# A change to a kernel

A Trainium2 kernel in raw Bass. Each change is traced through the code before it is run; then its result is given, and at the end why.

## The inputs

From the reference program:

~~~python
D_MODEL = 1024
BATCH = 1
SEQ = 1024
DEPTH = 1
DEC_BATCH = 1
DEC_SEQ = 32
PAST_LEN = 128
CHUNK = 64
D_POOL = 512
N_POOL_GROUPS = 4
POOL_GROUP = D_POOL // N_POOL_GROUPS
POOL_WINDOWS = (2, 4, 8, 16)
POOL_HIST = max(POOL_WINDOWS) - 1
D_CONV = 512
CONV_WIDTH = 31
CONV_HIST = CONV_WIDTH - 1
N_EXPERT_GROUPS = 4
EXPERTS_PER_GROUP = 8
TOP_K_INNER = 2
D_EXPERT = 256
IN_COLS = D_POOL + 2 * D_CONV + 2 * D_MODEL
RMS_EPS = 1e-6
LN_EPS = 1e-5
kernel_name = "gated_pool_conformer_hiermoe_stream"
_drawn_inputs = setup_inputs
def setup_inputs(seed: int = 0) -> dict:
    key = jax.random.key(seed)
    ks = jax.random.split(key, 24)
    n = lambda k, s, sc: jax.random.normal(k, s, jnp.float32) * sc
    G, E, F = N_EXPERT_GROUPS, EXPERTS_PER_GROUP, D_EXPERT
    return {
        'x_prompt': n(ks[0], (BATCH, SEQ, D_MODEL), 1.0),
        'x_sample': n(ks[1], (DEC_BATCH, DEC_SEQ, D_MODEL), 1.0),
        'state_pool': n(ks[2], (DEPTH, DEC_BATCH, POOL_HIST, D_POOL), 1.0),
        'state_conv': n(ks[3], (DEPTH, DEC_BATCH, CONV_HIST, D_CONV), 0.5),
        'g_mix': 1.0 + n(ks[4], (DEPTH, D_MODEL), 0.05),
        'w_in': n(ks[5], (DEPTH, D_MODEL, IN_COLS), D_MODEL ** -0.5),
        'w_pool_grp': n(ks[6], (DEPTH, N_POOL_GROUPS, POOL_GROUP, POOL_GROUP), POOL_GROUP ** -0.5),
        'pool_scale': 1.0 + n(ks[7], (DEPTH, D_POOL), 0.1),
        'w_pool_out': n(ks[8], (DEPTH, D_POOL, D_MODEL), D_POOL ** -0.5),
        'w_dw': n(ks[9], (DEPTH, CONV_WIDTH, D_CONV), CONV_WIDTH ** -0.5),
        'b_dw': n(ks[10], (DEPTH, D_CONV), 0.02),
        'ln_g': 1.0 + n(ks[11], (DEPTH, D_CONV), 0.05),
        'ln_b': n(ks[12], (DEPTH, D_CONV), 0.02),
        'w_conv_out': n(ks[13], (DEPTH, D_CONV, D_MODEL), D_CONV ** -0.5),
        'w_out': n(ks[14], (DEPTH, D_MODEL, D_MODEL), D_MODEL ** -0.5),
        'g_ffn': 1.0 + n(ks[15], (DEPTH, D_MODEL), 0.05),
        'w_rg': n(ks[16], (DEPTH, D_MODEL, G), D_MODEL ** -0.5),
        'b_rg': n(ks[17], (DEPTH, G), 0.01),
        'w_re': n(ks[18], (DEPTH, D_MODEL, G * E), D_MODEL ** -0.5),
        'b_re': n(ks[19], (DEPTH, G * E), 0.01),
        'w_gate': n(ks[20], (DEPTH, G, E, D_MODEL, F), D_MODEL ** -0.5),
        'w_up': n(ks[21], (DEPTH, G, E, D_MODEL, F), D_MODEL ** -0.5),
        'w_down': n(ks[22], (DEPTH, G, E, F, D_MODEL), F ** -0.5),
        'g_final': 1.0 + n(ks[23], (D_MODEL,), 0.05),
    }
def setup_inputs(seed=0):
    import zlib
    import numpy as np
    out = dict(_drawn_inputs(seed))
    spreads = {}
    factors = {'ln_b': 4.574, 'b_re': 3.455, 'b_rg': 5.94}
    for name, (base, spread) in spreads.items():
        noise = np.random.default_rng([zlib.crc32(name.encode()), seed]).standard_normal(out[name].shape)
        drawn = base * np.exp(spread * noise) if base else spread * noise
        out[name] = __import__('jax').numpy.asarray(drawn.astype(out[name].dtype))
    for name, factor in factors.items():
        out[name] = (out[name] * factor).astype(out[name].dtype)
    return out
~~~

## The kernel

This version passes the check below. Parts that the changes do not touch are left out, as marked.

~~~python
from contextlib import ExitStack
import concourse.bass as bass
from concourse import mybir
ACT = mybir.ActivationFunctionType
ALU = mybir.AluOpType
AX = mybir.AxisListType
F32 = mybir.dt.float32
F32R = mybir.dt.float32r
BF16 = mybir.dt.bfloat16
U32 = mybir.dt.uint32
I32 = mybir.dt.int32
P = 128
D = 1024
KD = D // P
SEQ = 1024
DEC = 32
LN_W = 272
T = SEQ + DEC
TILES = (T + P - 1) // P
LAST = T - (TILES - 1) * P
XS, XN = 4, 3
CH = T // 3
CHUNKS = 3
D_POOL = 512
D_CONV = 512
GR = D_POOL // P
PH = 15
CW = 31
HIST = CW - 1
UW = PH + SEQ + PH + DEC
VW = HIST + SEQ + HIST + DEC
CWID = SEQ + HIST + DEC
G = 4
E = 8
GE = G * E
F = 256
KF = F // P
NR = G + GE
CAP = 104
PASSES = (T + CAP - 1) // CAP
NOWHERE = 1.0e6
WB = 4
RMS_EPS = 1e-6
LN_EPS = 1e-5
def build(nc, I, O):
    with ExitStack() as ctx:
        def sem(name):
            return ctx.enter_context(nc.semaphore(name))
        cursor = [16512]
        def region(nbytes):
            o = cursor[0]
            cursor[0] += (nbytes + 31) // 32 * 32
            assert cursor[0] <= 229344, cursor
            return o
        def at(name, shape, dt, offset):
            return nc.alloc_sbuf_tensor_at(name, shape, dt, offset=offset)
        def small(name, shape, dt=F32):
            n = 4
            for s in shape[1:]:
                n *= s
            return at(name, shape, dt, region(n))
        HT = KD * T
        r_h = region((2 * HT + P - DEC) * 4)
        r_m = region(max(KD * T, TILES * D) * 4)
        r_uv = region(GR * (UW + VW) * 4)
        r_yp = region(2 * GR * T * 4)
        r_w = region(6 * KD * P * 4)
        r_s = region(2 * T * 4)
# ... lines 69 to 72 left out
        U = at("U", [P, GR, UW], F32, r_m)
        C = at("C", [P, GR, CWID], F32, r_uv)
        V = at("V", [P, GR, VW], F32, r_uv + GR * UW * 4)
# ... lines 76 to 81 left out
        W_AT = [(r_w + s * 4096, r_w + 12288 + s * 4096) for s in range(3)] + [(r_x, r_s + 4096)]
# ... lines 83 to 100 left out
        M = at("M", [P, KD, T], F32, r_m)
        x1 = at("x1", [P, TILES, D], F32, r_m)
        S = at("S", [P, 2, T], F32, r_s)
# ... lines 104 to 107 left out
        WO_AT = [[r_yp + q * 2 * T * 4 for q in range(4)], [r_uv + q * 8192 for q in range(4)]]
# ... lines 109 to 114 left out
        ident = small("ident", [P, P])
# ... lines 116 to 120 left out
        sumsq = small("sumsq", [P, TILES])
        rstd = small("rstd", [P, TILES])
        eps_rms = small("eps_rms", [P, 1])
# ... lines 124 to 128 left out
        L = at("L", [P, TILES, NR], F32, r_w + 21792)
        squares2 = at("squares2", [P, D], F32, r_s + 4096)
        cur = [r_wo]
        def const(name, shape, dt=F32, start=None):
            if start is not None:
                cur[0] = start
            n = 2 if dt is BF16 else 4
            for v in shape[1:]:
                n *= v
            o = cur[0]
            cur[0] += (n + 31) // 32 * 32
            return at(name, shape, dt, o)
# ... lines 141 to 160 left out
        den = const("den", N9)
# ... lines 162 to 174 left out
        A = const("A", [P, TILES, GE], BF16)
# ... lines 176 to 180 left out
        X = at("X", [P, 4, D], F32, r_h + 49152)
        Y = [at(f"Y{u}", [P, D], F32, o) for u, o in enumerate((r_uv + 24576, r_uv + 28672, r_s + 4352, r_wo))]
        XT = at("XT", [P, 2, KD, P], F32, r_yp + 24576)
        where = at("where", [P, 2, TILES, CAP], BF16, r_yp + 24576)
        sg = at("sg", [P, 2, KF, P], F32, r_w)
        AT_hi = at("AT_hi", [P, 2, KF, P], F32R, r_w + 2048)
        AT_lo = at("AT_lo", [P, 2, KF, P], F32R, r_w + 4096)
        AT = at("AT", [P, KF, P], F32, r_w + 6144)
        wdn_hi = [at("wdn_hi0", [P, D], F32R, r_w + 20480), at("wdn_hi1", [P, D], F32R, r_w + 12288)]
        end_hi = [at(f"end_hi{c}", [P, D], F32R, r_h + 49152 + c * 4096) for c in range(KF)]
        wdn_lo = [at(f"wdn_lo{u}", [P, KF, D], F32R, w_off[u] + 16384) for u in range(WB)]
        yy = at("yy", [P, TILES, 2, D], F32, r_uv)
        assert r_uv + TILES * 2 * D * 4 <= r_w + 24576
        wts = const("wts", [P, TILES, 2], start=r_h + 65536)
        g_idx = const("g_idx", [P, GE])
        wrap = const("wrap", [P, GE])
        found = const("found", [P, GE])
        s_idx = const("s_idx", [P, GE])
        slot_f = const("slot_f", [P, CAP])
        g_now = const("g_now", [P, 4], U32)
        s_now = const("s_now", [P, WB], U32)
        np_i = const("np_i", [P, 1], I32)
        assert cur[0] <= r_m
        g_fin_b = at("g_fin_b", [P, D], F32, r_w + 16384)
        sq3 = at("sq3", [P, 2, D], F32, r_s)
        H2 = nc.dram_tensor("H2", (T, D), F32, kind="Internal").ap()
        YK = nc.dram_tensor("YK", (2 * T, D), F32, kind="Internal").ap()
        ps = ctx.enter_context(nc.psum_tensor("ps", [P, 8, 512], F32))
        s_const = sem("s_const")
        s_x = [sem(f"s_x{b}") for b in range(XS)]
        s_w = [sem(f"s_w{q}") for q in range(4)]
        s_grpw = sem("s_grpw")
        s_grphi = sem("s_grphi")
        s_grplo = sem("s_grplo")
        s_evA = sem("s_evA")
        s_evD = sem("s_evD")
        s_sig = sem("s_sig")
        s_dhi = sem("s_dhi")
        s_dlo = sem("s_dlo")
        s_madd = sem("s_madd")
        s_hist = sem("s_hist")
# ... lines 222 to 287 left out
        s_sg = sem("s_sg")
        s_act = sem("s_act")
        s_prod = sem("s_prod")
        s_athi = sem("s_athi")
        s_dnhi = sem("s_dnhi")
        s_dnlo = sem("s_dnlo")
        s_down = sem("s_down")
        s_yA = sem("s_yA")
        s_yD = sem("s_yD")
        s_gc = sem("s_gc")
        s_f1 = sem("s_f1")
        s_gfin = sem("s_gfin")
        s_fq = sem("s_fq")
        s_fs = sem("s_fs")
        s_fr = sem("s_fr")
        s_fa = sem("s_fa")
        s_fo = sem("s_fo")
        s_tri = sem("s_tri")
        s_ct = sem("s_ct")
        s_wl = [sem(f"s_wl{u}") for u in range(WB)]
        s_xg = [sem(f"s_xg{u}") for u in range(4)]
        s_ys = [sem(f"s_ys{u}") for u in range(WB)]
        s_yy = [sem(f"s_yy{t}") for t in range(TILES)]
        w_in_v = I["w_in"][0].rearrange("(k p) m -> p k m", p=P)
        xp = I["x_prompt"][0]
        block = ctx.enter_context(nc.Block())
        def x_rows(t):
            return (xp[t * P:(t + 1) * P, :], P) if t < TILES - 1 else (I["x_sample"][0], LAST)
        def wait(eng, s, v):
            if not isinstance(v, int) or v > 0:
                eng.wait_ge(s, v)
        def groups(eng, step, p):
            for i in range(2):
                for u in range(WB):
                    step(p, i, u)
            with eng.Fori(2, GE // WB - 1) as i:
                for u in range(WB):
                    step(p, i, u)
            for u in range(WB):
                step(p, GE // WB - 1, u)
        def rounds(eng, one):
            one(0)
            eng.wait_ge(s_np, 1)
            n = eng.value_load(np_i[0:1, 0:1], min_val=1, max_val=PASSES)
            with eng.If(n > 1):
                with eng.Fori(1, n) as p:
                    one(p)
            return n
        def last(i, u):
            return isinstance(i, int) and i == GE // WB - 1 and u == WB - 1
        def runs(c, hist):
            a, b = c * CH, (c + 1) * CH
            out = []
            if a < SEQ:
                e = min(b, SEQ)
                out.append((0, hist + a, e - a))
            if b > SEQ:
                s = max(a, SEQ)
                out.append((s - a, 2 * hist + s, b - s))
            return out
        def turned(t, q, n):
            bank = (2 * t if t < 3 else 6) + q
            return ps[:, bank, :].rearrange("p (k t) -> p k t", k=4)[:, :, 0:n]
        GATE_P = D_POOL + 2 * D_CONV
        GATE_C = GATE_P + D
        PANELS = []
# ... lines 354 to 360 left out
        NPAN = len(PANELS)
        AT_PANEL = {p: m for m, p in enumerate(PANELS)}
        FIRST = 3
        def mm_count(m, c):
            return FIRST * c + m + 1 if m < FIRST else 3 * m + c + 1
        def depth(m):
            return GR if PANELS[m][0] in ("po", "co") else KD
        BY_ACT, BY_DVE = ("gb", "u", "gp", "gc"), ("ga", "po", "co")
# ... lines 369 to 371 left out
        EV_A = {p: i + 1 for i, p in enumerate(ev_A)}
        EV_D = {p: i + 1 for i, p in enumerate(ev_D)}
        def wait_evicted(eng, m, c):
            if PANELS[m][0] in BY_ACT:
                eng.wait_ge(s_evA, EV_A[(m, c)])
            else:
                eng.wait_ge(s_evD, EV_D[(m, c)])
        def bank_of(m, c):
            return 3 * (m % 2) + c
        def slot_of(m):
            return m if m <= FIRST else (m - FIRST - 1) % 3
        def slot_before(m):
            return m - 4 if m < 7 else m - 3
        def load_count(m):
            return 1 if m <= FIRST else (m - FIRST - 1) // 3 + 2
        def panel_source(m):
            kind, j = PANELS[m]
            if kind == "po":
                return w_po_v[:, :, j * P:(j + 1) * P]
            if kind == "co":
                return w_co_v[:, :, j * P:(j + 1) * P]
            col = {"u": 0, "ga": D_POOL, "gb": D_POOL + D_CONV, "gp": GATE_P, "gc": GATE_C}[kind] + j * P
            return w_in_v[:, :, col:col + P]
        GRP = [(g, c) for g in reversed(range(GR)) for c in range(CHUNKS)]
        LAST_CO = NPAN - 1
        w_po_v = I["w_pool_out"][0].rearrange("(k p) m -> p k m", p=P)
        w_co_v = I["w_conv_out"][0].rearrange("(k p) m -> p k m", p=P)
        w_out_v = I["w_out"][0].rearrange("(k p) m -> p k m", p=P)
        TAIL = [TILES - 1] + list(range(TILES - 1))
        LN_PIECES = [(a, min(LN_W, CWID - a)) for a in range(0, CWID, LN_W)]
        BIAS, LN_G, LN_B, SCALE = 0, GR, 2 * GR, 3 * GR
        @block.sync
        def _(sp):
            def panel_load(m):
                s, K = slot_of(m), depth(m)
                if m > FIRST:
                    sp.wait_ge(s_mm, mm_count(slot_before(m), 2))
                sp.dma_start(w_raw[s][:, 0:K], panel_source(m)).then_inc(s_w[s], 16)
            def wo_load(h, q):
                sp.dma_start(wo_raw[h][q][:], w_out_v[:, 2 * q:2 * q + 2, h * 512:(h + 1) * 512]).then_inc(s_wo[h][q], 16)
            def residual_load(n):
                h, t = divmod(n, TILES)
                src, rows = x_rows(t)
                sp.dma_start(xr[0:rows, n % 2, :], src[:, h * 512:(h + 1) * 512]).then_inc(s_xr[n % 2], 16)
            for t in range(TILES):
                src, n = x_rows(t)
# ... lines 418 to 424 left out
                if t == 5:
                    for q, v in enumerate(("b_dw", "ln_g", "ln_b", "pool_scale")):
                        sp.dma_start(vec_in[q * GR:(q + 1) * GR, :],
                                     I[v][0].rearrange("(g p) -> g p", p=P)).then_inc(s_hist, 16)
# ... lines 429 to 464 left out
            def h2_store(t):
                n = P if t < TILES - 1 else LAST
                sp.wait_ge(s_h2, t + 1)
                sp.dma_start(H2[t * P:t * P + n, :], h2[0:n, t % 2, :]).then_inc(s_h2st[t % 2], 16)
            def store(i, t):
                n = P if t < TILES - 1 else LAST
                dst = O["y_prompt"][0, t * P:(t + 1) * P, :] if t < TILES - 1 else O["y_sample"][0]
                sp.wait_ge(s_fo, i + 1)
                sp.dma_start(dst, x1[0:n, t, :]).then_inc(s_out, 16)
            gate_v = I["w_gate"][0].rearrange("g e (p c) f -> (g e) p c f", p=P)
            up_v = I["w_up"][0].rearrange("g e (p c) f -> (g e) p c f", p=P)
            down_v = I["w_down"][0].rearrange("g e (c p) d -> (g e) p c d", p=P)
            def load(e, it, u, part=None):
                parts = ((gate_v, wgu[u][:, 0], s_gu), (up_v, wgu[u][:, 1], s_gu), (down_v, wdn[u][:], s_down))
                for src, dst, s_used in parts if part is None else parts[part:part + 1]:
                    if part is None:
                        wait(sp, s_used, it - WB + 1)
                    s1 = src[e] if isinstance(e, int) else src[bass.ds(e, 1)].rearrange("a p k f -> (a p) k f")
                    sp.dma_start(dst, s1).then_inc(s_wl[u], 16)
# ... lines 484 to 517 left out
            for t in TAIL:
                n = P if t < TILES - 1 else LAST
                sp.dma_start(yy[0:n, t], YK.rearrange("(t k) d -> t k d", k=2)[t * P:t * P + n]).then_inc(s_yy[t], 16)
            for i, t in enumerate(TAIL):
                store(i, t)
# ... lines 523 to 525 left out
        def _(pool):
            pool.memset(ident[:], 0.0).then_inc(s_zero, 1)
            pool.wait_ge(s_zero, 1)
            pool.affine_select(out=ident[:], in_=ident[:], compare_op=ALU.not_equal, fill=1.0,
                               base=0, pattern=[[-1, P]], channel_multiplier=1).then_inc(s_ident, 1)
            pool.memset(eps_rms[:], RMS_EPS).then_inc(s_eps, 1)
            pool.memset(U[:, :, 0:PH], 0.0)
            pool.memset(V[:, :, 0:HIST], 0.0).then_inc(s_ident, 1)
# ... lines 534 to 538 left out
            def link(op):
                done[0] += 1
                op.then_inc(s_tr, 1)
                pool.wait_ge(s_tr, done[0])
            pool.wait_ge(s_ylo, len(GRP))
            link(pool.memset(tri[:], 1.0))
            pool.affine_select(out=tri[:], in_=tri[:], compare_op=ALU.is_gt, fill=0.0, base=0,
# ... lines 546 to 566 left out
            def gather(p, i, u):
                pool.wait_ge(s_gc, p * GE + i * WB + u + 1)
                pool.reg_add(g_bound, pool.zero_reg, T - 1)
                pool.indirect_dma_start(out=X[0:CAP, u, :], out_offset=None, in_=H2,
                                        in_offset=bass.IndirectOffsetOnAxis(ap=g_now[0:CAP, u:u + 1], axis=0),
                                        bounds_check=g_bound, oob_is_err=False).then_inc(s_xg[u], 16)
            def scatter(p, i, u):
                it = p * GE + i * WB + u
                pool.wait_ge(s_yA, it + 1)
                pool.wait_ge(s_yD, it + 1)
                pool.reg_add(s_bound, pool.zero_reg, 2 * T - 1)
                pool.indirect_dma_start(out=YK, out_offset=bass.IndirectOffsetOnAxis(ap=s_now[0:CAP, u:u + 1], axis=0),
                                        in_=Y[u][0:CAP, :], in_offset=None,
                                        bounds_check=s_bound, oob_is_err=False).then_inc(s_ys[u], 16)
            def ahead(p, i, u):
                gather(p, i + 1, u)
                scatter(p, i, u)
            def one(p):
                for u in range(WB):
                    gather(p, 0, u)
                for u in range(WB):
                    ahead(p, 0, u)
                with pool.Fori(1, GE // WB - 1) as i:
                    for u in range(WB):
                        ahead(p, i, u)
                for u in range(WB):
                    scatter(p, GE // WB - 1, u)
            rounds(pool, one)
        @block.scalar
        def _(act):
            def h_hi_copy(t):
                n = P if t < TILES - 1 else LAST
                act.wait_ge(s_xT, t + 1)
                for q in range(2):
                    a = act.activation(h_hi[:, 4 * q:4 * q + 4, t * P:t * P + n], turned(t, q, n), ACT.Copy)
                a.then_inc(s_hhi, 1)
            def split_hi(m):
                s, K = slot_of(m), depth(m)
                act.wait_ge(s_w[s], 16 * load_count(m))
                act.activation(w_hi[s][:, 0:K], w_raw[s][:, 0:K], ACT.Copy).then_inc(s_whi, 1)
            def grow(dst, row, m, c, hist, func):
                act.wait_ge(s_mm, mm_count(m, c))
                for (a, pos, w) in runs(c, hist):
                    op = act.activation(dst[:, row, pos:pos + w], ps[:, bank_of(m, c), a:a + w], func)
                op.then_inc(s_evA, 1)
            act.wait_ge(s_eps, 1)
            act.activation(first_root[:], eps_rms[:], ACT.Sqrt)
            for t in range(TILES):
# ... lines 615 to 618 left out
                act.activation(squares[0:n, :], xs[0:n, t % XS, :], ACT.Square,
                               accum_out=sumsq[0:n, t:t + 1]).then_inc(s_sq, 1)
                act.wait_ge(s_sq, t + 1)
                act.activation(rstd[0:n, t:t + 1], sumsq[0:n, t:t + 1], ACT.Sqrt, scale=1.0 / D, bias=eps_rms[0:n, :]).then_inc(s_std, 1)
                if t == 6:
                    act.wait_ge(s_ident, 2)
# ... lines 625 to 641 left out
            def diff_hi(n):
                g = GR - 1 - n
                act.wait_ge(s_diff, n + 1)
                act.activation(d_hi[:, g, :], diff[:], ACT.Copy).then_inc(s_dhi, 1)
            def group_hi(i):
                g, c = GRP[i]
                act.wait_ge(s_grp, i + 1)
                act.activation(y_hi[:, g, c * CH:(c + 1) * CH], ps[:, 6 + i % 2, 0:CH], ACT.Copy,
                               scale=vecs[:, SCALE + g:SCALE + g + 1]).then_inc(s_yhi, 1)
            def gate(m, c, dst):
                act.wait_ge(s_mm, mm_count(m, c))
                act.activation(dst[:, c * CH:(c + 1) * CH], ps[:, bank_of(m, c), 0:CH], ACT.Sigmoid).then_inc(s_evA, 1)
# ... lines 654 to 669 left out
            def ln_square(p):
                a, w = LN_PIECES[p]
                act.wait_ge(s_cen, p + 1)
                wait(act, s_var, p)
                act.activation(ln_sq[:, :, 0:w], C[:, :, a:a + w], ACT.Square).then_inc(s_csq, 1)
            def ln_root(p):
                w = LN_PIECES[p][1]
                act.wait_ge(s_var, p + 1)
                wait(act, s_norm, p)
                act.activation(ln_rstd[:, 0:w], ps[:, 7, 0:w], ACT.Sqrt, bias=eps_ln[:]).then_inc(s_lstd, 1)
            def swish(p):
                act.wait_ge(s_norm, p + 1)
                a, w = LN_PIECES[p]
                pieces = [(a, a, w)] if a + w <= SEQ else [(a, a, SEQ - a), (SEQ + HIST, SEQ, DEC)]
                for g in range(GR):
                    for (x, y, n) in pieces:
                        op = act.activation(C[:, g, y:y + n], C[:, g, x:x + n], ACT.Silu,
                                            scale=vecs[:, LN_G + g:LN_G + g + 1], bias=vecs[:, LN_B + g:LN_B + g + 1])
                op.then_inc(s_silu, 1)
            def m_hi(j):
                act.wait_ge(s_madd, 3 * (j + 1))
                act.activation(h_hi[:, j, :], M[:, j, :], ACT.Copy).then_inc(s_mhi, 1)
            def wo_split_hi(h, q):
                act.wait_ge(s_wo[h][q], 16)
                act.activation(wo_hi[h][q][:], wo_raw[h][q][:], ACT.Copy).then_inc(s_wohi, 1)
# ... lines 695 to 747 left out
            def h2_turned(t):
                n = P if t < TILES - 1 else LAST
                act.wait_ge(s_h2T, t + 1)
                wait(act, s_lg, t - 1)
                for q in range(2):
                    src = ps[:, 4 + q, :].rearrange("p (k t) -> p k t", k=4)[:, :, 0:n]
                    a = act.activation(h2T[:, t % 2, 4 * q:4 * q + 4, 0:n], src, ACT.Copy)
                a.then_inc(s_h2c, 1)
            for t in range(TILES):
                n = P if t < TILES - 1 else LAST
                act.wait_ge(s_res, TILES + t + 1)
                wait(act, s_sq2, t)
                act.activation(squares2[0:n, :], x1[0:n, t, :], ACT.Square, accum_out=sumsq[0:n, t:t + 1]).then_inc(s_sq2, 1)
                act.wait_ge(s_sq2, t + 1)
                act.activation(rstd[0:n, t:t + 1], sumsq[0:n, t:t + 1], ACT.Sqrt, scale=1.0 / D,
                               bias=eps_rms[0:n, :]).then_inc(s_std2, 1)
                if t >= 1:
                    h2_turned(t - 1)
# ... lines 766 to 770 left out
            def x_turned(it, b):
                act.wait_ge(s_tx, it + 1)
                wait(act, s_gu, it - 1)
                act.activation(XT[:, b, 0:4, 0:CAP], ps[:, 0, :].rearrange("p (c t) -> p c t", c=4)[:, :, 0:CAP], ACT.Copy).then_inc(s_xtA, 1)
            def y_out(it, u, uses):
                act.wait_ge(s_down, it + 1)
                wait(act, s_ys[u], 16 * uses)
                act.activation(Y[u][0:CAP, 0:512], ps[0:CAP, 4 + 2 * (u % 2), :], ACT.Copy).then_inc(s_yA, 1)
            def down_hi(p, i, u, halves):
                act.wait_ge(s_wl[u], 48 * (p * (GE // WB) + i + 1))
                for c in range(KF):
                    op = act.activation(halves[c][:], wdn[u][:, c, :], ACT.Copy)
                op.then_inc(s_dnhi, 1)
            def step(p, i, u):
# ... lines 785 to 789 left out
                act.wait_ge(s_gu, it + 1)
                wait(act, s_act, it - 1)
                act.activation(sg[:, b, :, 0:CAP], ps[:, 2 + b, 0:KF * CAP].rearrange("p (c t) -> p c t", c=KF), ACT.Silu).then_inc(s_sg, 1)
                if not (isinstance(i, int) and i == GE // WB - 1 and u == WB - 1):
                    x_turned(it + 1, 1 - b)
                if not (isinstance(i, int) and i == 0 and u == 0):
                    y_out(it - 1, (u - 1) % WB, p * (GE // WB) + i + (u - 1) // WB)
                if not last(i, u):
                    wait(act, s_down, it)
                    down_hi(p, i, u, wdn_hi)
            def one(p):
                x_turned(p * GE, 0)
                groups(act, step, p)
                y_out(p * GE + GE - 1, WB - 1, (p + 1) * (GE // WB) - 1)
            rounds(act, one)
            act.activation(den[:, 0:1], eps_rms[:], ACT.Sqrt)
            for i, t in enumerate(TAIL):
                n = P if t < TILES - 1 else LAST
                act.wait_ge(s_fa, i + 1)
                wait(act, s_fq, i - 1)
                act.activation(sq3[0:n, i % 2, :], x1[0:n, t, :], ACT.Square, accum_out=sumsq[0:n, t:t + 1]).then_inc(s_fq, 1)
                act.wait_ge(s_fq, i + 1)
                act.activation(rstd[0:n, t:t + 1], sumsq[0:n, t:t + 1], ACT.Sqrt, scale=1.0 / D,
                               bias=eps_rms[0:n, :]).then_inc(s_fs, 1)
        @block.vector
        def _(dve):
            def h_lo_split(t):
                n = P if t < TILES - 1 else LAST
                dve.wait_ge(s_hhi, t + 1)
                for q in range(2):
                    d = dve.tensor_tensor(h_lo[:, 4 * q:4 * q + 4, t * P:t * P + n], turned(t, q, n),
                                          h_hi[:, 4 * q:4 * q + 4, t * P:t * P + n].bitcast(F32), ALU.subtract)
                d.then_inc(s_hlo, 1)
            def split_lo(m):
                s, K = slot_of(m), depth(m)
                dve.wait_ge(s_whi, m + 1)
                dve.tensor_tensor(w_lo[s][:, 0:K], w_raw[s][:, 0:K], w_hi[s][:, 0:K].bitcast(F32),
                                  ALU.subtract).then_inc(s_wlo, 1)
            dve.wait_ge(s_const, 16)
            for t in range(TILES):
                n = P if t < TILES - 1 else LAST
                dve.wait_ge(s_std, t + 1)
                dve.reciprocal(rstd[0:n, t:t + 1], rstd[0:n, t:t + 1]).then_inc(s_rstd, 1)
                dve.wait_ge(s_rstd, t + 1)
                if t >= XN:
                    dve.wait_ge(s_xT, t - XN + 1)
                dve.scalar_tensor_tensor(out=xn[0:n, t % XN, :], in0=xs[0:n, t % XS, :], scalar=rstd[0:n, t:t + 1],
                                         in1=g_mix_b[0:n, :], op0=ALU.mult, op1=ALU.mult).then_inc(s_xn, 1)
                if t >= 1:
# ... lines 839 to 846 left out
            def glu(m, c):
                j = PANELS[m][1]
                dve.wait_ge(s_mm, mm_count(m, c))
                if m == 1 and c < 2:
                    dve.wait_ge(s_sig, 1)
                else:
                    dve.wait_ge(s_evA, EV_A[(m - 1, c)])
                for (a, pos, w) in runs(c, HIST):
                    op = dve.tensor_tensor(V[:, j, pos:pos + w], V[:, j, pos:pos + w], ps[:, bank_of(m, c), a:a + w], ALU.mult)
                op.then_inc(s_evD, 1)
# ... lines 857 to 871 left out
            ready = [1]
            def taps(count):
                for _ in range(count):
                    g = min(range(ready[0]), key=lambda g: (next_tap[g] == CW, last_tap[g]))
# ... lines 876 to 891 left out
            def link(op):
                pooled[0] += 1
                op.then_inc(s_pool, 1)
                dve.wait_ge(s_pool, pooled[0])
# ... lines 896 to 912 left out
            def diff_lo(n):
                g = GR - 1 - n
                dve.wait_ge(s_dhi, n + 1)
                dve.wait_ge(s_diff, n + 1)
                dve.tensor_tensor(d_lo[:, g, :], diff[:], d_hi[:, g, :].bitcast(F32), ALU.subtract).then_inc(s_dlo, 1)
            def group_lo(i):
                g, c = GRP[i]
                dve.wait_ge(s_yhi, i + 1)
                dve.scalar_tensor_tensor(out=y_lo[:, g, c * CH:(c + 1) * CH], in0=ps[:, 6 + i % 2, 0:CH],
                                         scalar=vecs[:, SCALE + g:SCALE + g + 1],
                                         in1=y_hi[:, g, c * CH:(c + 1) * CH].bitcast(F32),
                                         op0=ALU.mult, op1=ALU.subtract).then_inc(s_ylo, 1)
            def gated(m):
                j = PANELS[m][1]
                if j == 0:
                    dve.wait_ge(s_sT, 2)
                if j == KD - 1:
                    dve.wait_ge(s_tail, 64)
                for c in range(CHUNKS):
                    dve.wait_ge(s_evA, EV_A[(AT_PANEL[("gp", j)], c)])
                    dve.wait_ge(s_mm, mm_count(m, c))
                    dve.tensor_tensor(M[:, j, c * CH:(c + 1) * CH], S[:, j % 2, c * CH:(c + 1) * CH],
                                      ps[:, bank_of(m, c), 0:CH], ALU.mult).then_inc(s_evD, 1)
            def merged(m):
                j = PANELS[m][1]
                for c in range(CHUNKS):
                    dve.wait_ge(s_evA, EV_A[(AT_PANEL[("gc", j)], c)])
                    dve.wait_ge(s_mm, mm_count(m, c))
                    gc = Gc[j][:, c * CH:(c + 1) * CH]
                    dve.tensor_tensor(gc, gc, ps[:, bank_of(m, c), 0:CH], ALU.mult).then_inc(s_evD, 1)
                for c in range(CHUNKS):
                    mc = M[:, j, c * CH:(c + 1) * CH]
                    dve.wait_ge(s_evD, EV_D[(m, c)])
                    dve.tensor_tensor(mc, mc, Gc[j][:, c * CH:(c + 1) * CH], ALU.add).then_inc(s_madd, 1)
            def m_lo(j):
                dve.wait_ge(s_mhi, j + 1)
                dve.tensor_tensor(h_lo[:, j, :], M[:, j, :], h_hi[:, j, :].bitcast(F32), ALU.subtract).then_inc(s_mlo, 1)
            def wo_split_lo(h, q):
                dve.wait_ge(s_wohi, 4 * h + q + 1)
                dve.tensor_tensor(wo_lo[h][q][:], wo_raw[h][q][:], wo_hi[h][q][:].bitcast(F32), ALU.subtract).then_inc(s_wolo, 1)
            def wide(ap, w):
                return ap.unsqueeze(1).to_broadcast((P, GR, w))
            def ln_centre(p):
                a, w = LN_PIECES[p]
                dve.wait_ge(s_mean, p + 1)
                dve.tensor_tensor(C[:, :, a:a + w], C[:, :, a:a + w], wide(ps[:, 6, 0:w], w), ALU.subtract).then_inc(s_cen, 1)
            def ln_scale(p):
                a, w = LN_PIECES[p]
                dve.wait_ge(s_lstd, p + 1)
                dve.reciprocal(ln_rstd[:, 0:w], ln_rstd[:, 0:w]).then_inc(s_lrec, 1)
                dve.wait_ge(s_lrec, p + 1)
                dve.tensor_tensor(C[:, :, a:a + w], C[:, :, a:a + w], wide(ln_rstd[:, 0:w], w), ALU.mult).then_inc(s_norm, 1)
            def swish_split(p):
                a, w = LN_PIECES[p]
                e = min(a + w, T)
                dve.wait_ge(s_silu, p + 1)
                dve.tensor_copy(a_hi[:, :, a:e], C[:, :, a:e]).then_inc(s_ahi, 1)
                dve.wait_ge(s_ahi, p + 1)
                dve.tensor_tensor(a_lo[:, :, a:e], C[:, :, a:e], a_hi[:, :, a:e].bitcast(F32), ALU.subtract).then_inc(s_alo, 1)
            LN0 = AT_PANEL[("gc", 2)]
            TAPS = {3: 2, 4: 6, 6: 2, 7: 7, 9: 2, 10: 7, 14: 3, 15: 5, LN0 - 2: 6, LN0 - 1: 7, LN0: 3}
# ... lines 974 to 1054 left out
            def h2_tile(t):
                n = P if t < TILES - 1 else LAST
                dve.wait_ge(s_std2, t + 1)
                dve.reciprocal(rstd[0:n, t:t + 1], rstd[0:n, t:t + 1]).then_inc(s_rs2, 1)
                dve.wait_ge(s_rs2, t + 1)
                if t == 0:
# ... lines 1061 to 1067 left out
            for n in range(2 * TILES):
# ... lines 1069 to 1072 left out
                dve.tensor_tensor(x1[0:rows, t, h * 512:(h + 1) * 512], xr[0:rows, n % 2, :], ps[0:rows, n % 4, :],
                                  ALU.add).then_inc(s_res, 1)
                if n < 4:
                    wo_split_lo(1, n)
# ... lines 1077 to 1079 left out
            def chain(op):
                done[0] += 1
                op.then_inc(s_rt, 1)
                dve.wait_ge(s_rt, done[0])
            def b3(ap, n):
                return ap.unsqueeze(2).to_broadcast((P, TILES, n))
            def row(ap, n):
                return ap[:, 0:n].unsqueeze(1).to_broadcast((P, TILES, n))
# ... lines 1088 to 1096 left out
            def first_max(vals, best, eq, pick, n):
                chain(dve.tensor_reduce(best[:], vals, AX.X, ALU.max))
                chain(dve.tensor_tensor(eq[:], vals, b3(best[:], n), ALU.is_equal))
                chain(dve.scalar_tensor_tensor(out=eq[:], in0=eq[:], scalar=-2.0 * n, in1=row(io, n),
                                              op0=ALU.mult, op1=ALU.add))
                chain(dve.tensor_reduce(gmin[:], eq[:], AX.X, ALU.min))
                chain(dve.tensor_tensor(pick[:], eq[:], b3(gmin[:], n), ALU.is_equal))
# ... lines 1104 to 1115 left out
            chain(dve.tensor_tensor(A[:], flat[0], flat[1], ALU.add))
            dve.tensor_scalar(A[:, TILES - 1, :], A[:, TILES - 1, :], valid[:], None, ALU.mult).then_inc(s_cum, 1)
            for k in range(2):
                chain(dve.tensor_scalar(flat[k][:, TILES - 1, :], flat[k][:, TILES - 1, :], valid[:], None, ALU.mult))
# ... lines 1120 to 1131 left out
            def placed(k):
                return dve.tensor_tensor(where[:, k], slot_f[:].unsqueeze(1).to_broadcast((P, TILES, CAP)),
                                         b3(rank[:, :, k], CAP), ALU.is_equal)
# ... lines 1135 to 1144 left out
            chain(dve.tensor_reduce(np_f[:], ge8[:], AX.X, ALU.add))
            dve.tensor_scalar(np_i[:], np_f[:], 1.0, None, ALU.add).then_inc(s_np, 1)
            def x_turned(it, b):
                dve.wait_ge(s_tx, it + 1)
                wait(dve, s_gu, it - 1)
                dve.tensor_copy(XT[:, b, 4:8, 0:CAP], ps[:, 1, :].rearrange("p (c t) -> p c t", c=4)[:, :, 0:CAP]).then_inc(s_xtD, 1)
            def column(ap, e):
                return ap[0:CAP, e:e + 1] if isinstance(e, int) else ap[0:CAP, bass.ds(e, 1)]
            def g_column(e, u):
                dve.tensor_copy(g_now[0:CAP, u:u + 1], column(g_idx, e)).then_inc(s_gc, 1)
            def y_out(it, u, uses, e):
                dve.wait_ge(s_down, it + 1)
                wait(dve, s_ys[u], 16 * uses)
                dve.tensor_copy(s_now[0:CAP, u:u + 1], column(s_idx, e))
                dve.tensor_copy(Y[u][0:CAP, 512:1024], ps[0:CAP, 5 + 2 * (u % 2), :]).then_inc(s_yD, 1)
            def down_lo(it, u, halves):
                dve.wait_ge(s_dnhi, it + 1)
                for c in range(KF):
                    op = dve.tensor_tensor(wdn_lo[u][:, c, :], wdn[u][:, c, :], halves[c][:].bitcast(F32), ALU.subtract)
                op.then_inc(s_dnlo, 1)
            def step(p, i, u):
# ... lines 1166 to 1184 left out
                if not (isinstance(i, int) and i == 0 and u == 0):
                    y_out(it - 1, (u - 1) % WB, p * (GE // WB) + i + (u - 1) // WB, i * WB + u - 1)
                if not last(i, u):
                    down_lo(it, u, wdn_hi)
            PREP = 7
            def one(p):
                step_no = [0]
                def prep(op):
                    step_no[0] += 1
                    op.then_inc(s_prep, 1)
                    dve.wait_ge(s_prep, p * PREP + step_no[0])
                if not isinstance(p, int):
                    for k in range(2):
                        placed(k).then_inc(s_where, 1)
                dve.wait_ge(s_rows, p + 1)
                prep(dve.tensor_reduce(found[0:CAP], ps[0:CAP, 6, 0:2 * GE].rearrange("p (h e) -> p e h", h=2), AX.X, ALU.add))
                prep(dve.tensor_scalar(wrap[0:CAP], found[0:CAP], 0.0, NOWHERE, ALU.is_equal, ALU.mult))
                prep(dve.scalar_tensor_tensor(out=s_idx[0:CAP], in0=found[0:CAP], scalar=-1.0, in1=wrap[0:CAP], op0=ALU.add, op1=ALU.add))
                prep(dve.tensor_scalar(wrap[0:CAP], s_idx[0:CAP], float(T), 1.0, ALU.is_ge, ALU.mult))
                prep(dve.scalar_tensor_tensor(out=g_idx[0:CAP], in0=wrap[0:CAP], scalar=-float(T), in1=s_idx[0:CAP], op0=ALU.mult, op1=ALU.add))
                prep(dve.tensor_scalar(rank[:], rank[:], -float(CAP), None, ALU.add))
                for u in range(WB):
                    g_column(u, u)
                prep(dve.scalar_tensor_tensor(out=s_idx[0:CAP], in0=g_idx[0:CAP], scalar=2.0, in1=wrap[0:CAP], op0=ALU.mult, op1=ALU.add))
                x_turned(p * GE, 0)
                groups(dve, step, p)
                y_out(p * GE + GE - 1, WB - 1, (p + 1) * (GE // WB) - 1, GE - 1)
            rounds(dve, one)
            def rows_of(i):
                return P if TAIL[i] < TILES - 1 else LAST
            def add_expert(i, k, s_done):
                t, n = TAIL[i], rows_of(i)
                dve.scalar_tensor_tensor(out=x1[0:n, t, :], in0=yy[0:n, t, k, :], scalar=wts[0:n, t, k:k + 1],
                                         in1=x1[0:n, t, :], op0=ALU.mult, op1=ALU.add).then_inc(s_done, 1)
            def root(i):
                t, n = TAIL[i], rows_of(i)
                dve.wait_ge(s_fs, i + 1)
                dve.reciprocal(rstd[0:n, t:t + 1], rstd[0:n, t:t + 1]).then_inc(s_fr, 1)
            def finished(i):
                t, n = TAIL[i], rows_of(i)
                dve.wait_ge(s_fr, i + 1)
                dve.scalar_tensor_tensor(out=x1[0:n, t, :], in0=x1[0:n, t, :], scalar=rstd[0:n, t:t + 1],
                                         in1=g_fin_b[0:n, :], op0=ALU.mult, op1=ALU.mult).then_inc(s_fo, 1)
            dve.wait_ge(s_gfin, 16)
            for i, t in enumerate(TAIL):
                dve.wait_ge(s_yy[t], 16)
                add_expert(i, 0, s_f1)
                if i >= 2:
                    finished(i - 2)
                dve.wait_ge(s_f1, i + 1)
                add_expert(i, 1, s_fa)
                if i >= 1:
                    root(i - 1)
            finished(TILES - 2)
            root(TILES - 1)
            finished(TILES - 1)
        @block.tensor
        def _(pe):
            def product(m, c, hi, lo):
                s, K = slot_of(m), depth(m)
                for k in range(K):
                    for q, (a, r) in enumerate(((w_hi, hi), (w_hi, lo), (w_lo, hi))):
                        op = pe.matmul(ps[:, bank_of(m, c), 0:CH], a[s][:, k, :], r[:, k, c * CH:(c + 1) * CH],
                                       start=(k == 0 and q == 0), stop=(k == K - 1 and q == 2))
                op.then_inc(s_mm, 1)
            def turn(t):
                n = P if t < TILES - 1 else LAST
                pe.wait_ge(s_xn, t + 1)
                if t >= 4:
                    pe.wait_ge(s_hlo, t)
                for k in range(KD):
                    op = pe.transpose(turned(t, k // 4, n)[:, k % 4, :], xn[0:n, t % XN, k * P:(k + 1) * P], ident[0:n, 0:n])
                op.then_inc(s_xT, 1)
            def first_panels(m, c):
                pe.wait_ge(s_hlo, min(TILES, ((c + 1) * CH + P - 1) // P))
                pe.wait_ge(s_wlo, m + 1)
                if m == 2:
                    wait_evicted(pe, 0, c)
                product(m, c, h_hi, h_lo)
# ... lines 1264 to 1289 left out
            def tails(src, n, starts):
                for q in range(2):
                    for g in range(GR):
                        op = pe.transpose(ps[0:n, 6 + q, g * P:(g + 1) * P], src[:, g, starts[q]:starts[q] + n], ident[:])
                op.then_inc(s_sT, 1)
            def grouped(i):
# ... lines 1296 to 1307 left out
                op.then_inc(s_grp, 1)
            def ln_sum(src, bank, p, s_done):
                w = LN_PIECES[p][1]
                for g in range(GR):
                    op = pe.matmul(ps[:, bank, 0:w], ln_mean[:], src(g), start=(g == 0), stop=(g == GR - 1))
                op.then_inc(s_done, 1)
            def mean(p):
                a, w = LN_PIECES[p]
                if p == 0:
                    pe.wait_ge(s_sC, 2)
                    pe.wait_ge(s_conv, CW * GR)
                wait(pe, s_cen, p)
                ln_sum(lambda g: C[:, g, a:a + w], 6, p, s_mean)
            def variance(p):
                w = LN_PIECES[p][1]
                pe.wait_ge(s_csq, p + 1)
                wait(pe, s_lstd, p)
                ln_sum(lambda g: ln_sq[:, g, 0:w], 7, p, s_var)
            LN0 = AT_PANEL[("gc", 2)]
            MEAN_AFTER = {(LN0, 1): 0, (LN0, 2): 1, (LN0 + 1, 1): 2, (LN0 + 2, 0): 3}
            VAR_AFTER = {(LN0 + 1, 0): 0, (LN0 + 1, 2): 1, (LN0 + 2, 1): 2, (LN0 + 3, 0): 3}
            GROUPS_AFTER = {(5, 0): (0,), (5, 1): (1,), (5, 2): (2,), (8, 0): (3,), (8, 1): (4,), (8, 2): (5,),
                            (12, 0): (6,), (12, 1): (7,), (12, 2): (8,), (13, 0): (9, 10), (13, 1): (11,)}
            OPERANDS = {"po": (y_hi, y_lo), "co": (a_hi, a_lo)}
            for m in range(FIRST, NPAN):
# ... lines 1333 to 1335 left out
                if kind == "po" and j == 0:
                    pe.wait_ge(s_ylo, len(GRP))
                if kind == "co" and j == 0:
                    pe.wait_ge(s_alo, len(LN_PIECES))
                for c in range(CHUNKS):
                    wait_evicted(pe, m - 2, c)
# ... lines 1342 to 1354 left out
            def h2_turn(t):
                n = P if t < TILES - 1 else LAST
                pe.wait_ge(s_h2, t + 1)
                wait(pe, s_h2c, t)
                for c in range(KD):
                    m = pe.transpose(ps[:, 4 + c // 4, (c % 4) * P:(c % 4) * P + n], h2[0:n, t % 2, c * P:(c + 1) * P],
                                     ident[0:n, 0:n])
                m.then_inc(s_h2T, 1)
            def logits(t):
                n = P if t < TILES - 1 else LAST
                pe.wait_ge(s_h2c, t + 1)
                for c in range(KD):
                    m = pe.matmul(ps[0:n, 6, t * NR:(t + 1) * NR], h2T[:, t % 2, c, 0:n], w_r[:, c, :],
                                  start=(c == 0), stop=(c == KD - 1))
                m.then_inc(s_lg, 1)
# ... lines 1370 to 1417 left out
            def x_turn(it, u, quarter):
                pe.wait_ge(s_xg[u], 16 * (quarter + 1))
                wait(pe, s_xtA, it)
                wait(pe, s_xtD, it)
                for c in range(KD):
                    r = P if c == 0 else CAP
                    m = pe.transpose(ps[:, c // 4, (c % 4) * P:(c % 4) * P + r], X[0:r, u, c * P:(c + 1) * P], ident[0:r, 0:r])
                m.then_inc(s_tx, 1)
            def down(it, u, halves):
                b = u % 2
                pe.wait_ge(s_act, it + 1)
                wait(pe, s_yA, it - 1)
                wait(pe, s_yD, it - 1)
                pe.wait_ge(s_dnlo, it + 1)
                for h in range(2):
                    cols = slice(h * 512, (h + 1) * 512)
                    for c in range(KF):
                        for q, (a, w) in enumerate(((AT_hi, halves[c][:, cols]), (AT_lo, halves[c][:, cols]),
                                                    (AT_hi, wdn_lo[u][:, c, cols]))):
                            m = pe.matmul(ps[:, 4 + 2 * b + h, :], a[:, b, c, :], w, start=(c + q == 0),
                                          stop=(c == KF - 1 and q == 2))
                m.then_inc(s_down, 1)
            def step(p, i, u):
# ... lines 1441 to 1452 left out
                m.then_inc(s_gu, 1)
                if not (isinstance(i, int) and i == GE // WB - 1 and u == WB - 1):
                    x_turn(it + 1, (u + 1) % WB, p * (GE // WB) + i + (u + 1) // WB)
                if not (isinstance(i, int) and i == 0 and u == 0):
                    down(it - 1, (u - 1) % WB, wdn_hi)
            def one(p):
                wait(pe, s_yA, p * GE)
                for k in range(2):
                    pe.wait_ge(s_where, 2 * p + k + 1)
                    for t in range(TILES):
                        m = pe.matmul(ps[0:CAP, 6, 0:2 * GE], where[:, k, t, :], slot_rows[:, k, t].rearrange("p h e -> p (h e)"),
                                      start=(t + k == 0), stop=(t == TILES - 1 and k == 1))
                m.then_inc(s_rows, 1)
                x_turn(p * GE, 0, p * (GE // WB))
                groups(pe, step, p)
                down(p * GE + GE - 1, WB - 1, end_hi)
            rounds(pe, one)
_INS = ['x_prompt', 'x_sample', 'state_pool', 'state_conv', 'g_mix', 'w_in', 'w_pool_grp', 'pool_scale',
        'w_pool_out', 'w_dw', 'b_dw', 'ln_g', 'ln_b', 'w_conv_out', 'w_out', 'g_ffn', 'w_rg', 'b_rg', 'w_re',
        'b_re', 'w_gate', 'w_up', 'w_down', 'g_final']
_OUTS = [('y_prompt', (1, SEQ, D)), ('y_sample', (1, DEC, D)), ('new_pool_prompt', (1, 1, PH, D_POOL)),
         ('new_conv_prompt', (1, 1, HIST, D_CONV)), ('new_pool_sample', (1, 1, PH, D_POOL)),
         ('new_conv_sample', (1, 1, HIST, D_CONV))]
def kernel(**inputs):
    import numpy as _np
    import concourse.bacc as _bacc
    from concourse.bass_utils import run_bass_kernel_spmd as _run
    nc = _bacc.Bacc("TRN2", target_bir_lowering=False, num_devices=1)
    arrays, ins, outs = {}, {}, {}
    for name in _INS:
        a = _np.ascontiguousarray(inputs[name])
        arrays[f"in_{name}"] = a
        ins[name] = nc.dram_tensor(f"in_{name}", a.shape, mybir.dt.from_np(a.dtype), kind="ExternalInput").ap()
    for name, shape in _OUTS:
        outs[name] = nc.dram_tensor(f"out_{name}", shape, F32, kind="ExternalOutput").ap()
    build(nc, ins, outs)
    r = _run(nc, [arrays], core_ids=[0])
    return tuple(r.results[0][f"out_{name}"] for name, _ in _OUTS)
~~~

## The check

Each version is built for the chip and then run in the instruction-level simulator with its race detector on. The run must end, and the outputs must be finite and agree with the reference within bounds. A version can fail by a data race, a semaphore race, a deadlock, NaN or inf, wrong values, a read of memory that it has not written, or a refusal by the build. The simulator fills memory that was never written with NaN and refuses most reads of bytes that still belong to an earlier tile.

## Change 1, to the kernel above

~~~diff
--- before.py
+++ after.py
@@ -40,6 +40,7 @@
 PASSES = (T + CAP - 1) // CAP
 NOWHERE = 1.0e6
 WB = 4
+SUMMED = (0, 2, 4, 6)
 RMS_EPS = 1e-6
 LN_EPS = 1e-5
 def build(nc, I, O):
@@ -203,6 +204,7 @@
         assert cur[0] <= r_m
         g_fin_b = at("g_fin_b", [P, D], F32, r_w + 16384)
         sq3 = at("sq3", [P, 2, D], F32, r_s)
+        w_diag = at("w_diag", [P, len(SUMMED), 2, P], F32, r_yp + 24576)
         H2 = nc.dram_tensor("H2", (T, D), F32, kind="Internal").ap()
         YK = nc.dram_tensor("YK", (2 * T, D), F32, kind="Internal").ap()
         ps = ctx.enter_context(nc.psum_tensor("ps", [P, 8, 512], F32))
@@ -300,6 +302,9 @@
         s_fq = sem("s_fq")
         s_fs = sem("s_fs")
         s_fr = sem("s_fr")
+        s_wd = sem("s_wd")
+        s_yend = sem("s_yend")
+        s_ps = sem("s_ps")
         s_fa = sem("s_fa")
         s_fo = sem("s_fo")
         s_tri = sem("s_tri")
@@ -399,6 +404,9 @@
         w_out_v = I["w_out"][0].rearrange("(k p) m -> p k m", p=P)
         TAIL = [TILES - 1] + list(range(TILES - 1))
         LN_PIECES = [(a, min(LN_W, CWID - a)) for a in range(0, CWID, LN_W)]
+        ADDED = [t for t in TAIL if t not in SUMMED]
+        def total(t, n):
+            return ps[:, t:t + 2, :].rearrange("p h d -> p (h d)") if t in SUMMED else x1[0:n, t, :]
         BIAS, LN_G, LN_B, SCALE = 0, GR, 2 * GR, 3 * GR
         @block.sync
         def _(sp):
@@ -802,12 +810,15 @@
                 groups(act, step, p)
                 y_out(p * GE + GE - 1, WB - 1, (p + 1) * (GE // WB) - 1)
             rounds(act, one)
-            act.activation(den[:, 0:1], eps_rms[:], ACT.Sqrt)
+            act.activation(den[:, 0:1], eps_rms[:], ACT.Sqrt).then_inc(s_yend, 1)
             for i, t in enumerate(TAIL):
                 n = P if t < TILES - 1 else LAST
-                act.wait_ge(s_fa, i + 1)
+                if t in SUMMED:
+                    act.wait_ge(s_ps, SUMMED.index(t) + 1)
+                else:
+                    act.wait_ge(s_fa, ADDED.index(t) + 1)
                 wait(act, s_fq, i - 1)
-                act.activation(sq3[0:n, i % 2, :], x1[0:n, t, :], ACT.Square, accum_out=sumsq[0:n, t:t + 1]).then_inc(s_fq, 1)
+                act.activation(sq3[0:n, i % 2, :], total(t, n), ACT.Square, accum_out=sumsq[0:n, t:t + 1]).then_inc(s_fq, 1)
                 act.wait_ge(s_fq, i + 1)
                 act.activation(rstd[0:n, t:t + 1], sumsq[0:n, t:t + 1], ACT.Sqrt, scale=1.0 / D,
                                bias=eps_rms[0:n, :]).then_inc(s_fs, 1)
@@ -1210,34 +1221,41 @@
                 groups(dve, step, p)
                 y_out(p * GE + GE - 1, WB - 1, (p + 1) * (GE // WB) - 1, GE - 1)
             rounds(dve, one)
-            def rows_of(i):
-                return P if TAIL[i] < TILES - 1 else LAST
-            def add_expert(i, k, s_done):
-                t, n = TAIL[i], rows_of(i)
+            for q, t in enumerate(SUMMED):
+                for k in range(2):
+                    dve.tensor_scalar(w_diag[:, q, k, :], ident[:], wts[:, t, k:k + 1], None, ALU.mult).then_inc(s_wd, 1)
+            def rows_of(t):
+                return P if t < TILES - 1 else LAST
+            def add_expert(t, k, s_done):
+                n = rows_of(t)
                 dve.scalar_tensor_tensor(out=x1[0:n, t, :], in0=yy[0:n, t, k, :], scalar=wts[0:n, t, k:k + 1],
                                          in1=x1[0:n, t, :], op0=ALU.mult, op1=ALU.add).then_inc(s_done, 1)
-            def root(i):
-                t, n = TAIL[i], rows_of(i)
+            def add(t):
+                dve.wait_ge(s_yy[t], 16)
+                add_expert(t, 0, s_f1)
+                dve.wait_ge(s_f1, ADDED.index(t) + 1)
+                add_expert(t, 1, s_fa)
+            def finish(t):
+                i, n = TAIL.index(t), rows_of(t)
                 dve.wait_ge(s_fs, i + 1)
                 dve.reciprocal(rstd[0:n, t:t + 1], rstd[0:n, t:t + 1]).then_inc(s_fr, 1)
-            def finished(i):
-                t, n = TAIL[i], rows_of(i)
                 dve.wait_ge(s_fr, i + 1)
-                dve.scalar_tensor_tensor(out=x1[0:n, t, :], in0=x1[0:n, t, :], scalar=rstd[0:n, t:t + 1],
+                dve.scalar_tensor_tensor(out=x1[0:n, t, :], in0=total(t, n), scalar=rstd[0:n, t:t + 1],
                                          in1=g_fin_b[0:n, :], op0=ALU.mult, op1=ALU.mult).then_inc(s_fo, 1)
             dve.wait_ge(s_gfin, 16)
-            for i, t in enumerate(TAIL):
-                dve.wait_ge(s_yy[t], 16)
-                add_expert(i, 0, s_f1)
-                if i >= 2:
-                    finished(i - 2)
-                dve.wait_ge(s_f1, i + 1)
-                add_expert(i, 1, s_fa)
-                if i >= 1:
-                    root(i - 1)
-            finished(TILES - 2)
-            root(TILES - 1)
-            finished(TILES - 1)
+            add(TILES - 1)
+            finish(TILES - 1)
+            add(1)
+            finish(0)
+            add(3)
+            finish(1)
+            finish(2)
+            add(5)
+            finish(3)
+            finish(4)
+            add(7)
+            for t in (5, 6, 7):
+                finish(t)
         @block.tensor
         def _(pe):
             def product(m, c, hi, lo):
@@ -1467,6 +1485,29 @@
                 groups(pe, step, p)
                 down(p * GE + GE - 1, WB - 1, end_hi)
             rounds(pe, one)
+            def keep_running(bank, count):
+                for _ in range(count):
+                    pe.matmul(ps[:, bank, 0:2 * P].rearrange("p (b t) -> p b t", b=2), ident[:],
+                              ident[:].unsqueeze(1).to_broadcast((P, 2, P)), start=True, stop=True)
+            def residual(t):
+                for h in range(2):
+                    pe.matmul(ps[:, t + h, :], ident[:], x1[:, t, h * 512:(h + 1) * 512], start=True, stop=False)
+            def experts(t):
+                pe.wait_ge(s_yy[t], 16)
+                for k in range(2):
+                    for h in range(2):
+                        m = pe.matmul(ps[:, t + h, :], w_diag[:, SUMMED.index(t), k, :], yy[:, t, k, h * 512:(h + 1) * 512],
+                                      start=False, stop=(k == 1))
+                m.then_inc(s_ps, 1)
+            residual(0)
+            residual(2)
+            pe.wait_ge(s_wd, 2 * len(SUMMED))
+            pe.wait_ge(s_yend, 1)
+            keep_running(6, 7)
+            residual(4)
+            residual(6)
+            for t in SUMMED:
+                experts(t)
 _INS = ['x_prompt', 'x_sample', 'state_pool', 'state_conv', 'g_mix', 'w_in', 'w_pool_grp', 'pool_scale',
         'w_pool_out', 'w_dw', 'b_dw', 'ln_g', 'ln_b', 'w_conv_out', 'w_out', 'g_ffn', 'w_rg', 'b_rg', 'w_re',
         'b_re', 'w_gate', 'w_up', 'w_down', 'g_final']
~~~

### Trace

1. The hunks, in order.
 - `SUMMED = (0, 2, 4, 6)`: four token tiles.
 - `w_diag`: `[P, 4, 2, P]` F32 at `r_yp + 24576`.
 - `s_wd`, `s_yend`, `s_ps`: three new semaphores.
 - `ADDED` and `total(t, n)`: PSUM banks t and t+1 for summed tiles, `x1` otherwise.
 - Scalar: the closing `den` activation increments `s_yend`; the Square reads `total` after `s_ps` or `s_fa`.
 - Vector: eight `tensor_scalar` writes to `w_diag`; `add(t)` for odd tiles and tile 8; `finish(t)` in a new interleaving.
 - Tensor: `residual`, `keep_running`, `experts` on banks 0 to 7, reading `x1`, `ident`, `w_diag`, `yy`.
 - No hunk touches the body of the sync queue or the allocation of `yy`.

2. Counts on the vector and scalar queues. `TAIL` is 8,0,1,...,7, so `ADDED` is [8,1,3,5,7]. `add` is called for 8,1,3,5,7, which gives `s_f1` and `s_fa` the values 1 to 5 in index order. `finish` is called for 8,0,1,2,3,4,5,6,7, which is `TAIL` order, so `s_fs >= i + 1`, `s_fr >= i + 1` and `s_fo` agree with the stores' `sp.wait_ge(s_fo, i + 1)`. Trips: i=0 (tile 8) needs `s_fa >= 1`, issued by `add(TILES - 1)` first. i=4 (tile 3) needs `s_fa >= 3`, from `add(3)`, well before `finish(3)`. i=8 (tile 7) needs `s_fa >= 5`, from `add(7)`, before the last loop. No cycle there.

3. Tensor counts. `s_wd` gets 4 × 2 = 8, and the wait is `2 * len(SUMMED)` = 8. `s_yend` gets one increment. `s_ps` goes 1 to 4 in the order 0,2,4,6, and scalar waits for `SUMMED.index(t) + 1`. The vector queue posts all eight `s_wd` before its first tail wait, so the tensor queue cannot be held by `finish`. No hang.

4. Does `residual(0)` or `residual(2)`, issued before any new wait, collide in banks 0 to 3? The last `down` waits `pe.wait_ge(s_act, it + 1)` for the last item. The lines that post `s_act` and the gate matmuls are in the left-out part of `step`, but `down` consumes `AT_hi` and `AT_lo`, the halves of the product of gate and up, and the gate matmuls consume the `XT` that scalar and vector copied out of banks 0 and 1. The printed waits point to those reads being past. Nothing printed contradicts it, though the exact lines are not visible.

5. Do banks 4 to 7 still hold the last down projection? With u=3 it is in banks 6 and 7. Scalar reads bank 6 in `y_out` and later posts `s_yend`; vector reads bank 7 in its `y_out` and later posts `s_wd`. Both are waited for before `keep_running(6, 7)`, whose arguments are bank 6 and count 7. The Trainium skill's PSUM page describes the ScalarE and VectorE queues as strict FIFO, so these later increments stand behind the reads. `residual(6)` comes after `keep_running`, so its `start=True` opens bank 6 afresh. Banks 4 and 5 belong to u=2 and are read earlier still on the same queues.

6. Accumulation groups. Each bank gets one `start=True` matmul from `residual`, then two `start=False` matmuls from `experts`. Each half has its own bank, so no second start clears an open group. The operands are F32 with 512 output columns, one bank. `total(t, n)` has one PSUM input for the vector instruction beside SBUF `g_fin_b`. All legal.

7. Reuse of `x1`. `residual(t)` reads `x1[:, t]`, and `finish(t)` overwrites it after `s_fs`, which follows `s_ps`, which follows all the tensor work on t. Ordered.

8. Who else owns the bytes of `w_diag`? Its size is 4·2·128·4 = 4096 bytes at `r_yp + 24576`. `XT` begins at the same offset and its buffer 0 is 8·128·4 = 4096 bytes; `where` is there too. The vector queue writes `w_diag` after its last `y_out`, which waited for the last `s_down`; the tensor queue had by then issued and completed its `XT` and `where` reads. That overlap closes.

9. A third tenant: `yy = at("yy", [P, TILES, 2, D], F32, r_uv)` takes 9·2·1024·4 = 73728 bytes from `r_uv`. With UW = 15+1024+15+32 = 1086 and VW = 30+1024+30+32 = 1116, the size of `r_uv` is 4·2202·4 = 35232, a multiple of 32, so `r_yp` = `r_uv` + 35232. The size of `r_yp` is 2·4·1056·4 = 33792, so `r_w` = `r_uv` + 69024, and the printed assert on `r_w + 24576` shows that `yy` is meant to run over all of `r_yp`. `w_diag` therefore occupies `r_uv` + 59808 to + 63904.

10. One tile of `yy` is 2·1024·4 = 8192 bytes. Tile 7 occupies `r_uv` + 57344 to + 65536. The whole of `w_diag` lies inside `yy[:, 7]`: bytes 2464 to 6560 of it, the end of k=0 and the first part of k=1.

11. Is the load of tile 7 ordered with `w_diag`? The sync queue does `for t in TAIL: ... sp.dma_start(yy[0:n, t], ...).then_inc(s_yy[t], 16)` with no wait between tiles; any waits are in the left-out lines ahead of it, which the diff does not alter. Those lines cannot wait on `s_wd` or `s_ps`, which did not exist. The stores, which wait on `s_fo`, are issued after all the loads. So the load of tile 7 depends neither on the eight vector writes nor on the tensor reads of `w_diag`.

12. Could some chain still order them? The `w_diag` reads in `experts(6)` come after `pe.wait_ge(s_yy[6], 16)`. Tile 7 is the next DMA on the queue, issued without waiting for tile 6's consumers. No printed edge leads from `experts` to that DMA, and `experts` never waits on `s_yy[7]`. Its write into these bytes is unordered with the tensor reads on every schedule. If it lands before the vector writes, `add(7)` reads diagonals as expert rows; if after, `experts` multiplies by expert rows.

13. Weighing. Semaphore counts, banks and operand rules close. The fault in steps 9 to 12 is structural: the `w_diag` accesses and the DMA into `yy[:, 7]` share 4096 bytes per partition with nothing between them. Values would also be wrong, but a race detector meets the unordered pair first. The forecast is a data race in SBUF between the tile-7 load and `w_diag`.

Verdict before the run: it fails with a data race (chance of passing: 3 in 100).

### Result

The version failed with a data race.

~~~text
RaceCondition: Single-core race (core 0)
WRITE(yy_199) without proper synchronization with prior op WRITE(w_diag_211) which is DVE instruction #764, but this WRITE is only synchronized with DVE instructions through #763. The current op is SDMA packets on HWDGE queue of SP (qSPDynamicHW) engines 0,1,2,3,4,5,6,7,8,9,10,11,12,13,14,15 (#211 on engine 0).
Prior Instruction I-3939 : DVE TensorScalarPtr out=[dt.float32@w_diag_211_set:[[1024, 128], [1, 128]]] in=[dt.float32@ident_121_set:[[128, 128], [1, 128]], dt.float32@wts_200_set:[[18, 128], [1, 1]]] op0=AluOpType.mult reverse0=False op1=AluOpType.bypass reverse1=False apply_transpose=False is_tensor_scalar_addr=False is_scalar_tensor_tensor=False is_tensor_tensor_scan=False negate_second_output=False  update:S[s_wd]++1
Current Instruction I-575 :  SP DMACopy out=[dt.float32@yy_199_set+14336:[[18432, 128], [1, 2048]]] in=[dt.float32@YK_set+1835008:[[2048, 128], [1, 2048]]] queue=qSPDynamicHW mode=Copy oob_is_err=True cce_op=AluOpType.bypass single_packet=False ant_dge_precooked=True  update:S[s_yy7]+=16
~~~

## Trying a fix

Step 11 found it. The current write, SP I-575, starts at element 14336 of `yy`, 7 × 2048, hence tile 7. The prior write, DVE #764 (I-3939), is the first `w_diag` product, and SP is synchronized only through #763. A disjoint home, the finished `X[:, 2]`, removes the conflict.

~~~diff
--- before.py
+++ after.py
@@ -205,5 +205,5 @@
         g_fin_b = at("g_fin_b", [P, D], F32, r_w + 16384)
         sq3 = at("sq3", [P, 2, D], F32, r_s)
-        w_diag = at("w_diag", [P, len(SUMMED), 2, P], F32, r_yp + 24576)
+        w_diag = at("w_diag", [P, len(SUMMED), 2, P], F32, r_h + 57344)
         H2 = nc.dram_tensor("H2", (T, D), F32, kind="Internal").ap()
         YK = nc.dram_tensor("YK", (2 * T, D), F32, kind="Internal").ap()
~~~

`w_diag` now fills `r_h + 57344` to `+ 61440`, above both `end_hi` tiles and below `wts`, outside `yy`, `x1`, `g_fin_b` and `sq3`. The last gather into `X[:, 2]` and its transposes precede the final `s_down`, which the vector queue awaits. No count changes and no space is added. The risks are a left-out tenant of these bytes and a later tail fault that the first race hid; both look small, so a pass is likely. Chance of passing: 91 in 100.

The patched version passed the check.

The simulator run confirms that the reported race is gone and that no second fault showed; the patched version was not run on a chip. The patch cures the fault, because `w_diag` and `yy[:, 7]` no longer share bytes. It adds no wait and gives up no part of the change. That no left-out tenant uses slot 2 of `X` in the tail is borne out by the pass, not by printed lines.

## Why change 1 failed

The rule comes from the message: a DMA's write needs synchronization with an engine's earlier write of the same bytes. Before the change, the vector queue wrote nothing there after its last `y_out`, and the message shows the load ordered after the vector work before `w_diag`.

A chip could be harmed too (not run): expert rows could replace diagonals before the tensor engine reads them, or diagonals could replace rows before `add(7)` reads them.

The trace in hindsight. The forecast was right. Steps 9 to 11 decided it, and their byte sums recount correctly.

Step 12 is false in "if after, `experts` multiplies by expert rows": a load that lands after the last `w_diag` read leaves both uses intact. Step 13 repeats this in "Values would also be wrong"; they may be wrong, depending on timing.

The message pairs the load with the vector write that step 11 covers; step 12 dwells on the tensor reads. Step 4 rested partly on left-out lines of `step`, and step 11 on left-out sync lines. The patched version keeps the same banks and semaphore counts and passed, which supports steps 2 to 7 in the simulator only.

To carry over. When a new buffer is laid at a fixed offset in a reused region, compare its byte range with that of every other tenant, including a large buffer that starts in an earlier region. Where two ranges overlap, find what orders each pair of accesses of which at least one is a write, be it a wait, a chain of waits or a queue order that is guaranteed for those accesses.
